# A change to a kernel

A Trainium2 kernel in Tile. Each change is traced through the code before it is run; then its result is given, and at the end why.

## The inputs

From the reference program:

~~~python
D_MODEL = 2048
BATCH = 1
SEQ = 256
DEPTH = 1
CHUNK = 64
HEAD_DIM = 64
D_MIX = D_MODEL
N_HEADS_A = (D_MIX // 2) // HEAD_DIM
N_KV_A = N_HEADS_A // 4
WINDOW = 128
N_PREV_A = WINDOW // CHUNK
N_HEADS_B = (D_MIX // 2) // HEAD_DIM
N_PREV_B = 8
REL_CLIP = 128
N_REL = 2 * REL_CLIP + 1
DA_Q = N_HEADS_A * HEAD_DIM
DA_KV = N_KV_A * HEAD_DIM
DB = N_HEADS_B * HEAD_DIM
D_IN = DA_Q + 2 * DA_KV + 3 * DB
N_GROUPS = 4
EXPERTS_PER_GROUP = 8
N_EXPERTS = N_GROUPS * EXPERTS_PER_GROUP
TOP_K_INNER = 2
D_EXPERT = D_MODEL // 4
EPS = 1e-6
NEG_INF = -1e30
kernel_name = "hybrid_chunk_swa_relbias_hiermoe"
_drawn_inputs = setup_inputs
def setup_inputs(seed: int = 0) -> dict:
    key = jax.random.key(seed)
    ks = jax.random.split(key, 24)
    f32 = jnp.float32
    L = DEPTH
    def nrm(k, shape, s):
        return jax.random.normal(k, shape, f32) * s
    return {
        "x": nrm(ks[0], (BATCH, SEQ, D_MODEL), 1.0),
        "c": nrm(ks[1], (BATCH, D_MODEL), 1.0),
        "w_ada": nrm(ks[2], (L, D_MODEL, 6 * D_MODEL), 0.5 * D_MODEL ** -0.5),
        "b_ada": nrm(ks[3], (L, 6 * D_MODEL), 0.02),
        "g_mix": 1.0 + nrm(ks[4], (L, D_MODEL), 0.02),
        "w_in": nrm(ks[5], (L, D_MODEL, D_IN), D_MODEL ** -0.5),
        "sinks_a": nrm(ks[6], (L, N_HEADS_A), 0.5),
        "rel_bias_b": nrm(ks[7], (L, N_HEADS_B, N_REL), 0.2),
        "g_out_a": 1.0 + nrm(ks[8], (L, DA_Q), 0.02),
        "g_out_b": 1.0 + nrm(ks[9], (L, DB), 0.02),
        "w_out": nrm(ks[10], (L, D_MIX, D_MODEL), D_MIX ** -0.5),
        "g_ffn": 1.0 + nrm(ks[11], (L, D_MODEL), 0.02),
        "w_router_group": nrm(ks[12], (L, D_MODEL, N_GROUPS), D_MODEL ** -0.5),
        "b_router_group": nrm(ks[13], (L, N_GROUPS), 0.01),
        "w_router_expert": nrm(ks[14], (L, D_MODEL, N_EXPERTS), D_MODEL ** -0.5),
        "b_router_expert": nrm(ks[15], (L, N_EXPERTS), 0.01),
        "w_gate": nrm(ks[16], (L, N_EXPERTS, D_MODEL, D_EXPERT), D_MODEL ** -0.5),
        "w_up": nrm(ks[17], (L, N_EXPERTS, D_MODEL, D_EXPERT), D_MODEL ** -0.5),
        "w_down": nrm(ks[18], (L, N_EXPERTS, D_EXPERT, D_MODEL), D_EXPERT ** -0.5),
        "w_ada_final": nrm(ks[19], (D_MODEL, 2 * D_MODEL), 0.5 * D_MODEL ** -0.5),
        "b_ada_final": nrm(ks[20], (2 * D_MODEL,), 0.02),
        "g_final": 1.0 + nrm(ks[21], (D_MODEL,), 0.02),
    }
def setup_inputs(seed=0):
    import zlib
    import numpy as np
    out = dict(_drawn_inputs(seed))
    spreads = {}
    factors = {'g_mix': 7.524,
     'sinks_a': 4.817,
     'rel_bias_b': 2.797,
     'g_out_a': 8.0,
     'g_out_b': 7.481,
     'g_ffn': 5.402,
     'b_router_group': 8.0,
     'b_router_expert': 8.0,
     'g_final': 8.025,
     'b_ada_final': 2.848}
    for name, (base, spread) in spreads.items():
        noise = np.random.default_rng([zlib.crc32(name.encode()), seed]).standard_normal(out[name].shape)
        drawn = base * np.exp(spread * noise) if base else spread * noise
        out[name] = __import__('jax').numpy.asarray(drawn.astype(out[name].dtype))
    for name, factor in factors.items():
        out[name] = (out[name] * factor).astype(out[name].dtype)
    return out
~~~

## The kernel

This version passes the check below. Parts that the changes do not touch are left out, as marked.

~~~python
import math
from contextlib import ExitStack
import concourse.bass as bass
import concourse.tile as tile
from concourse import mybir
from concourse._compat import with_exitstack
from concourse.masks import make_identity
F32 = mybir.dt.float32
I32 = mybir.dt.int32
AF = mybir.ActivationFunctionType
ALU = mybir.AluOpType
AX = mybir.AxisListType
PSUM = bass.MemoryType.PSUM
D = 2048
SEQ = 256
EPS = 1e-6
NA = 16
NB = 16
HD = 64
D_IN = 4608
NG, EPG, NE = 4, 8, 32
FE = 512
REL = 257
UW = 384
SLOTS = 32
NEG = -1e30
RING = 6
VECTOR_TILES = [2, 3, 2, 3, 2, 3, 2, 3, 2, 3, 2, 3, 2, 2, 2, 2, 3, 2, 1, 0]
ROW_ADA, ROW_FIN, ROW_MIX, ROW_FFN, ROW_GFIN, ROW_OA, ROW_OB = 0, 24, 32, 36, 40, 44, 46
class Ring:
    def __init__(self, nc, pool, depth):
        self.nc, self.pool, self.depth = nc, pool, depth
        self.items, self.tiles, self.free = [], [], []
    def add(self, shape, source):
        self.items.append((shape, source))
        self.free.append(False)
        return len(self.items) - 1
    def pump(self):
        while len(self.tiles) < len(self.items):
            i = len(self.tiles)
            if i >= self.depth and not all(self.free[: i - self.depth + 1]):
                return
            shape, source = self.items[i]
            t = self.pool.tile([128, 4096], F32, tag="ring", name=f"ring{i}")[:, 0 : math.prod(shape)]
            if len(shape) == 2:
                v = t.rearrange("p (a b) -> p a b", a=shape[0])
            else:
                v = t.rearrange("p (a b c) -> p a b c", a=shape[0], b=shape[1])
            if isinstance(source, list):
                for n, part in enumerate(source):
                    self.nc.sync.dma_start(out=v[:, :, n, :], in_=part)
            else:
                self.nc.sync.dma_start(out=t.rearrange("p (a b) -> p a b", a=shape[0]), in_=source)
            self.tiles.append(v)
    def get(self, i):
        self.pump()
        return self.tiles[i]
    def release(self, i):
        self.free[i] = True
        self.pump()
@with_exitstack
def block_kernel(ctx: ExitStack, tc: tile.TileContext, a: dict):
    nc = tc.nc
    V, S, G, PE = nc.vector, nc.scalar, nc.gpsimd, nc.tensor
    ctx.enter_context(tc.manual_schedule())
    const = ctx.enter_context(tc.tile_pool(name="const", bufs=1))
    ringp = ctx.enter_context(tc.tile_pool(name="ringp", bufs=RING))
    keep = ctx.enter_context(tc.tile_pool(name="keep", bufs=1))
    small = ctx.enter_context(tc.tile_pool(name="small", bufs=2))
    ring = Ring(nc, ringp, RING)
    ada, fin = a["w_ada"], a["w_ada_final"]
    w_in, w_out = a["w_in"], a["w_out"]
    def rows(w, row, n, col, width):
        return w[row : row + 128 * n, col : col + width].rearrange("(k p) n -> p k n", p=128)
# ... lines 75 to 78 left out
    vec_tiles = []
    for name, w, col in (("gt1", ada, 2 * D), ("sh2", ada, 3 * D), ("sc2", ada, 4 * D), ("gt2", ada, 5 * D), ("scf", fin, D), ("shf", fin, 0)):
        for c in (0,) if name == "shf" else (0, 1024):
            vec_tiles += [((name, c // 512), k, 4, 1024, rows(w, k * 512, 4, col + c, 1024)) for k in range(4)]
# ... lines 83 to 85 left out
    order = []
    for (name, h, src), count in zip(pe_tiles, VECTOR_TILES):
        part = ring.add((8, 512), src)
        extra = [(vn, k, n, ring.add((n, width), vs)) for vn, k, n, width, vs in vec_tiles[:count]]
        del vec_tiles[:count]
        order.append((name, h, part, extra))
    assert not vec_tiles
    shf_tiles = [ring.add((4, 1024), rows(fin, 512 * i, 4, 1024, 1024)) for i in range(4)]
    moe_tiles = []
    for g in range(8):
        e0 = 4 * g
        gu = []
        for J in range(4):
            for w in ("w_gate", "w_up"):
                part = a[w][:, J * 512 : (J + 1) * 512, :].rearrange("e (p j) f -> p e (j f)", j=4)
                gu.append([ring.add((2, 4, 512), part[:, e0 + 2 * h : e0 + 2 * h + 2, :]) for h in range(2)])
        dn = []
        if g < 7:
            for fc in range(4):
                part = a["w_down"][:, fc * 128 : (fc + 1) * 128, :].rearrange("e p n -> p e n")
                dn.append([ring.add((2, 2048), part[:, e0 + 2 * h : e0 + 2 * h + 2, :]) for h in range(2)])
        else:
            wd = a["w_down"][e0 : e0 + 4].rearrange("e (f p) n -> p e f n", p=128)
# ... lines 109 to 115 left out
    big = keep.tile([128, 2, D], F32, name="big")
    crow = big[0:16, 0, 0:128]
    S.dma_start(out=crow, in_=a["c"].rearrange("o (k p) -> (o k) p", p=128))
    x1 = keep.tile([128, 2, D], F32, name="x1")
    nc.sync.dma_start(out=x1, in_=a["x"].rearrange("(t p) n -> p t n", p=128))
    ring.pump()
    pr = const.tile([128, 512], F32, name="pr")
# ... lines 123 to 127 left out
        S.dma_start(out=pr[row : row + n, :], in_=src.rearrange("o (r q) -> (o r) q", q=512))
    U = a["scratch"]
    ident = const.tile([128, 128], F32, name="ident")
    make_identity(nc, ident)
    ones = const.tile([128, 128], F32, name="ones")
    G.memset(ones, 1.0)
    tri = const.tile([128, 128], F32, name="tri")
    G.iota(tri, pattern=[[1, 128]], base=0, channel_multiplier=-1, allow_small_or_imprecise_dtypes=True)
    V.tensor_scalar(tri, tri, 0.0, None, op0=ALU.is_gt)
    absm = const.tile([128, 256], F32, name="absm")
    G.iota(absm, pattern=[[-1, 256]], base=128, channel_multiplier=1, allow_small_or_imprecise_dtypes=True)
# ... lines 139 to 141 left out
    slot = const.tile([128, 128], F32, name="slot")
    G.iota(slot, pattern=[[1, 128]], base=-1000, channel_multiplier=0, allow_small_or_imprecise_dtypes=True)
    first = const.tile([128, 8], F32, name="first")
    G.iota(first, pattern=[[1, 8]], base=-100, channel_multiplier=0, allow_small_or_imprecise_dtypes=True)
    def pick(r, m):
        return ident[:, r : r + 1].to_broadcast([128, m])
    def rsqrt_mean(src, scale, n, name):
        v = small.tile([128, n], F32, tag=f"rv{n}", name=f"rv_{name}")
        V.tensor_scalar(v, src, scale, EPS, op0=ALU.mult, op1=ALU.add)
        l = small.tile([128, n], F32, tag=f"rl{n}", name=f"rl_{name}")
        S.activation(l, v, AF.Sqrt)
        r = keep.tile([128, n], F32, name=f"r_{name}")
        V.reciprocal(r, l)
        V.tensor_tensor(l, r, r, op=ALU.mult)
        V.tensor_tensor(l, l, v, op=ALU.mult)
        V.tensor_scalar(l, l, -0.5, 1.5, op0=ALU.mult, op1=ALU.add)
        V.tensor_tensor(r, r, l, op=ALU.mult)
        return r
    posk = keep.tile([128, 2, NE], F32, name="posk")
    comb = keep.tile([128, 2, NE], F32, name="comb")
    gsc2 = keep.tile([128, 16], F32, name="gsc2")
    sh2c = keep.tile([128, 16], F32, name="sh2c")
    R = {n: keep.tile([128, 512], F32, name=f"R_{n}") for n in ("gt2", "scf", "shf")}
    cact = keep.tile([128, 16], F32, name="cact")
    rounds = keep.tile([1, NE], I32, name="rounds")
    busy = keep.tile([1, 8], I32, name="busy")
    most = keep.tile([1, 1], I32, name="most")
    with ExitStack() as sa:
        pa = sa.enter_context(tc.tile_pool(name="pa", bufs=1))
        pa2 = sa.enter_context(tc.tile_pool(name="pa2", bufs=2))
        ps = sa.enter_context(tc.tile_pool(name="ps", bufs=2, space=PSUM))
        def bank(tag, name, bufs=2):
            return ps.tile([128, 512], F32, tag=tag, name=name, bufs=bufs)
        pc = bank("m", "pc", 1)
        PE.transpose(pc[:, 0:16], crow, ident[0:16, 0:16])
        ce = pa.tile([128, 16], F32, name="ce")
        S.activation(ce, pc[:, 0:16], AF.Exp, scale=-1.0)
        V.tensor_scalar(ce, ce, 1.0, None, op0=ALU.add)
        V.reciprocal(ce, ce)
        V.tensor_tensor(cact, pc[:, 0:16], ce, op=ALU.mult)
        sinks = const.tile([128, NA], F32, name="sinks")
        S.dma_start(out=sinks, in_=a["sinks_a"].broadcast_to([128, NA]))
        wr = const.tile([128, 16, 36], F32, name="wr")
        br = const.tile([1, 36], F32, name="br")
        S.dma_start(out=br[:, 0:4], in_=a["b_router_group"])
        S.dma_start(out=br[:, 4:36], in_=a["b_router_expert"])
        oT = pa.tile([128, 16, SEQ], F32, name="oT")
        stage = oT[:, 0:4, :].rearrange("p k n -> p (k n)")
        for n0, n, w in ((0, 4, "w_router_group"), (4, 32, "w_router_expert")):
            part = stage[:, n0 * 16 : (n0 + n) * 16]
            S.dma_start(out=part.rearrange("p (J jn) -> p J jn", J=4), in_=a[w].rearrange("(J p j) n -> p J (j n)", p=128, j=4))
            G.tensor_copy(wr[:, :, n0 : n0 + n], part.rearrange("p (k n) -> p k n", k=16))
        rel = oT[0:NB, 4:6, :].rearrange("p k n -> p (k n)")
        S.dma_start(out=rel[:, 0:256], in_=a["rel_bias_b"][:, 1:REL])
        G.tensor_copy(rel[:, 256:UW], rel[:, 255:256].to_broadcast([NB, UW - 256]))
        G.dma_start(out=U, in_=rel[:, 0:UW])
        p0 = bank("t", "p0")
        p1 = bank("t", "p1")
        for q in range(4):
            PE.transpose(p0[:, q * 128 : (q + 1) * 128], pr[:, q * 128 : (q + 1) * 128], ident)
        for q in range(4):
            PE.transpose(p1[:, q * 128 : (q + 1) * 128], pr[:, q:512:4], ident)
        def columns(psum, row, n):
            return psum.rearrange("p (q r) -> p r q", q=4)[:, row : row + n, :]
        bmod = pa.tile([128, 2, 4, 4], F32, name="bmod")
        for s in range(2):
            V.tensor_scalar(bmod[:, s], columns(p0, ROW_ADA + 4 * s, 4), float(s), None, op0=ALU.add)
        gmix = pa.tile([128, 4, 4], F32, name="gmix")
        V.tensor_copy(gmix, columns(p0, ROW_MIX, 4))
        gout = pa.tile([128, 4, 4], F32, name="gout")
        V.tensor_copy(gout, columns(p0, ROW_OA, 4))
        gffn = pa.tile([128, 4, 4], F32, name="gffn")
        V.tensor_copy(gffn, columns(p1, ROW_FFN, 4))
        bsh2 = pa.tile([128, 4, 4], F32, name="bsh2")
        V.tensor_copy(bsh2, columns(p1, ROW_ADA + 12, 4))
        bsc2 = pa.tile([128, 4, 4], F32, name="bsc2")
        V.tensor_scalar(bsc2, columns(p1, ROW_ADA + 16, 4), 1.0, None, op0=ALU.add)
        goutc = gout.rearrange("p r q -> p (r q)")
        ss = pa.tile([128, 2], F32, name="ss")
# ... lines 221 to 223 left out
        hT = pa.tile([128, 16, SEQ], F32, name="hT")
        for t in range(2):
            V.tensor_scalar(big[:, t, :], x1[:, t, :], r1[:, t : t + 1], None, op0=ALU.mult)
        oT_flat = oT.rearrange("p k n -> p (k n)")
        def turn_x():
            for k2 in range(8):
                pt = bank(("w", "s")[k2 % 2], f"xt{k2}")
                for kk in range(2):
                    for t in range(2):
                        c = 2 * k2 + kk
                        PE.transpose(pt[:, kk * 256 + t * 128 : kk * 256 + (t + 1) * 128], big[:, t, c * 128 : (c + 1) * 128], ident)
                S.copy(hT[:, 2 * k2 : 2 * k2 + 2, :].rearrange("p k n -> p (k n)"), pt)
        bflat = big.rearrange("p t n -> p (t n)")
        qA = oT[:, 0:8, :]
# ... lines 238 to 241 left out
        for q, (gemv, parts) in enumerate(first_quarters):
            mods = bank("t", f"mods{q}")
            on_vector = gemv[:3] if q else []
            acc = pa2.tile([128, 1024], F32, tag="acc", name=f"acc_first{q}").rearrange("p (s n) -> p s n", s=2) if q else None
            for i, idx in enumerate(gemv):
                w = ring.get(idx)
                for k in range(4):
                    c = cact[:, 4 * i + k : 4 * i + k + 1]
                    if idx not in on_vector:
                        for s in range(2):
                            r = 64 * s + 32 * (k % 2)
                            PE.matmul(
                                mods[r : r + 32, :], lhsT=c.to_broadcast([128, 32]), rhs=w[:, k, s, :],
                                start=i == len(on_vector) and k < 2, stop=i == 3 and k > 1 and not (q and k == 2), skip_group_check=True,
                            )
                    elif i or k:
                        V.scalar_tensor_tensor(acc, w[:, k], c, acc, op0=ALU.mult, op1=ALU.add)
                    else:
                        V.tensor_scalar(acc, w[:, k], c, None, op0=ALU.mult)
                ring.release(idx)
                if q == 0 and i == 1:
# ... lines 263 to 265 left out
            if q:
                for s in range(2):
                    PE.matmul(mods[64 * s : 64 * s + 32, :], lhsT=ones[:, 0:32], rhs=acc[:, s], start=False, stop=True, skip_group_check=True)
            row = oT_flat[:, 2048 + (q % 2) * 512 : 2560 + (q % 2) * 512]
            S.copy(row, mods)
            pt = bank("t", f"mod{q}")
            for c in range(4):
                PE.transpose(pt[:, c * 128 : (c + 1) * 128], row[:, c * 128 : (c + 1) * 128], ident)
            cols = small.tile([128, 2, 4], F32, tag="mod", name=f"mod{q}")
            V.tensor_reduce(cols, pt.rearrange("p (c s h r) -> p s c h r", c=4, s=2, h=2)[:, :, :, :, 0], axis=AX.X, op=ALU.add)
            V.tensor_tensor(cols, cols, bmod[:, :, q, :], op=ALU.add)
            V.tensor_tensor(cols[:, 1, :], cols[:, 1, :], gmix[:, q, :], op=ALU.mult)
            for c in range(4):
                k = 4 * q + c
                if c % 2:
                    S.activation(hT[:, k, :], hT[:, k, :], AF.Identity, bias=cols[:, 0, c : c + 1], scale=cols[:, 1, c : c + 1])
                else:
                    V.tensor_scalar(hT[:, k, :], hT[:, k, :], cols[:, 1, c : c + 1], cols[:, 0, c : c + 1], op0=ALU.mult, op1=ALU.add)
# ... lines 284 to 299 left out
        S.dma_start(out=kS[0:64], in_=kA[64:128])
        S.dma_start(out=kS[64:128], in_=kA[0:64])
        for s in range(4):
            dst = qA[:, 2 * s : 2 * s + 2, :].rearrange("p c n -> p (c n)")
            if s % 2:
                S.activation(dst, early[s], AF.Identity, scale=0.125)
            else:
                V.tensor_scalar(dst, early[s], 0.125, None, op0=ALU.mult)
        V.tensor_copy(vA.rearrange("p t n -> p (t n)"), early_v)
        accs = {}
        hflat = hT.rearrange("p k n -> p (k n)")
        gt1bc = hflat[:, 0:D]
        crt = pa.tile([128, 36], F32, name="crt")
        def vec_step(name, k, n, idx, kk):
            w = ring.get(idx)
            c = n * k + kk
            if c == 0:
                accs[name] = pa2.tile([128, 1024], F32, tag="acc", name=f"acc_{name[0]}{name[1]}")[:, 0 : 4096 // n]
                V.tensor_scalar(accs[name], w[:, 0, :], cact[:, 0:1], None, op0=ALU.mult)
            else:
                V.scalar_tensor_tensor(accs[name], w[:, kk, :], cact[:, c : c + 1], accs[name], op0=ALU.mult, op1=ALU.add)
            if kk == n - 1:
                ring.release(idx)
                if c == 15:
                    later.append([3, lambda: vec_finish(name)])
        def vec_steps(most=99):
            while queue and most and not (queue[0][1] == 0 and queue[0][4] == 0 and len(accs) == 2):
                vec_step(*queue.pop(0))
                most -= 1
        def vec_finish(name):
            acc = accs.pop(name)
            name, lead = name
            pm = bank("m", f"pm_{name}{lead}", 1)
            n = acc.shape[1] // 512
            for J in range(n):
                q = 32 * (lead + J)
                PE.matmul(pm[q : q + 32, :], lhsT=ones[:, 0:32], rhs=acc[:, J * 512 : (J + 1) * 512], start=True, stop=name != "gt1")
                if name == "gt1":
                    PE.matmul(pm[q : q + 32, :], lhsT=pick(ROW_ADA + 8 + lead + J, 32), rhs=pr, start=False, stop=True)
            part = slice(32 * lead, 32 * (lead + n))
            r = R[{"sh2": "scf", "sc2": "shf"}.get(name, name)]
            S.copy(r[part, :], pm[part, :])
            if name in ("sh2", "sc2") and lead:
                later.append([1, lambda: perm_columns(name, r)])
        def perm_columns(name, r):
            pm = bank("m", f"pp_{name}", 1)
            for q in range(4):
                PE.transpose(pm[:, q * 128 : (q + 1) * 128], r[:, q:512:4], ident)
            cols = pm.rearrange("p (q r) -> p r q", q=4)[:, 0:128:32, :]
            if name == "sh2":
                V.tensor_tensor(sh2c.rearrange("p (r q) -> p r q", q=4), cols, bsh2, op=ALU.add)
                later.append([1, router_row])
            else:
                g = gsc2.rearrange("p (r q) -> p r q", q=4)
                V.tensor_tensor(g, cols, bsc2, op=ALU.add)
                V.tensor_tensor(g, g, gffn, op=ALU.mult)
        def spread(r, dst, J):
            pm = bank("m", "pm_bc", 1)
            PE.matmul(pm, lhsT=pick(32 * J, 128), rhs=r, start=True, stop=True)
            S.copy(dst[:, J * 512 : (J + 1) * 512], pm)
        def router_row():
            pm = bank("m", "pm_rr", 1)
            PE.matmul(pm[:, 0:36], lhsT=ones[0:1, 0:128], rhs=br, start=True, stop=False)
            for k in range(16):
                PE.matmul(pm[:, 0:36], lhsT=sh2c[:, k : k + 1].to_broadcast([128, 128]), rhs=wr[:, k, :], start=False, stop=k == 15)
            V.tensor_copy(crt, pm[:, 0:36])
        half = {
            "qB0": oT[:, 8:12, :], "kB1": oT[:, 12:16, :],
            "kB0": bflat[:, 1536:2560].rearrange("p (c n) -> p c n", c=4), "vB0": bflat[:, 2560:3584].rearrange("p (t n) -> p t n", t=2),
            "qB1": pa.tile([128, 4, SEQ], F32, name="qB1"), "vB1": pa.tile([128, 2, 512], F32, name="vB1"),
        }
        sq = {"A": pa.tile([128, SEQ], F32, name="sqA"), "B": pa.tile([128, SEQ], F32, name="sqB")}
        rO = {}
        live = {}
        bias_tiles = {}
        def bias_B(pair):
            bt = pa2.tile([128, 2, 256], F32, tag="biasB", name=f"biasB{pair}")
            src = bass.AP(tensor=U.tensor, offset=U.offset + 2 * pair * UW, ap=[[1, 128], [UW, 2], [1, 256]])
            S.dma_start(out=bt, in_=src)
            G.memset(bt[0:64, :, 0:64], NEG)
            bias_tiles[pair] = bt
        def scores(kind, h):
            if kind == "A":
                b, kv = 64 * (h % 2), h // 4
                q, k = qA[b : b + 64, h // 2, :], (kA if kv % 2 == h % 2 else kS)[b : b + 64, kv // 2, :]
                bias = pa2.tile([128, 256], F32, tag="biasA", name=f"biasA{h}")
                G.tensor_scalar(bias, absm, -(2.0 ** (-8.0 * (h + 1) / NA)), None, op0=ALU.mult)
            else:
                i = h % 8
                b = 64 * (i % 2)
                q, k = half[f"qB{h // 8}"][b : b + 64, i // 2, :], half[f"kB{h // 8}"][b : b + 64, i // 2, :]
                bias = bias_tiles[h // 2][:, h % 2, ::-1]
            sp = bank("s", f"sp{kind}{h}")
            PE.matmul(sp[:, 0:128], lhsT=q[:, 0:128], rhs=k[:, 0:128], start=True, stop=True)
            PE.matmul(sp[:, 128:384], lhsT=q[:, 128:256], rhs=k, start=True, stop=True)
            yield
            st = pa2.tile([128, 384], F32, tag="st", name=f"st{kind}{h}")
            m = small.tile([128, 2], F32, tag="mx", name=f"mx{kind}{h}")
            low = -3e38
            V.tensor_tensor_reduce(st[:, 0:128], sp[:, 0:128], bias[:, 128:256], 1.0, low, ALU.add, ALU.max, m[:, 0:1])
            V.tensor_tensor_reduce(st[:, 128:384], sp[:, 128:384], bias, 1.0, low, ALU.add, ALU.max, m[:, 1:2])
            if kind == "B" and h % 2 and h // 2 < 6:
                bias_B(h // 2 + 2)
            if kind == "A":
                V.tensor_scalar(m, m, sinks[:, h : h + 1], -1.0, op0=ALU.max, op1=ALU.mult)
            else:
                V.tensor_scalar(m, m, -1.0, None, op0=ALU.mult)
            yield
            den = small.tile([128, 2], F32, tag="den", name=f"den{kind}{h}")
            S.activation(st[:, 0:128], st[:, 0:128], AF.Exp, bias=m[:, 0:1], accum_out=den[:, 0:1])
            S.activation(st[:, 128:384], st[:, 128:384], AF.Exp, bias=m[:, 1:2], accum_out=den[:, 1:2])
            if kind == "A":
                es = small.tile([128, 2], F32, tag="es", name=f"es{h}")
                S.activation(es, m, AF.Exp, bias=sinks[:, h : h + 1])
            yield
            if kind == "A":
                V.tensor_tensor(den, den, es, op=ALU.add)
            V.reciprocal(den, den)
            G.tensor_scalar(st[:, 0:128], st[:, 0:128], den[:, 0:1], None, op0=ALU.mult)
            G.tensor_scalar(st[:, 128:384], st[:, 128:384], den[:, 1:2], None, op0=ALU.mult)
            live[kind, h] = st
        def turn(kind, h):
            st = live.pop((kind, h))
            tp = bank("t", f"tp{kind}{h}")
            for i in range(3):
                PE.transpose(tp[:, i * 128 : (i + 1) * 128], st[:, i * 128 : (i + 1) * 128], ident)
            pt = pa2.tile([128, 384], F32, tag="pt", name=f"pt{kind}{h}")
            S.copy(pt, tp[:, 0:384])
            live["T", kind, h] = pt
        def values(kind, h):
            pt = live.pop(("T", kind, h))
            c = h // 2
            b = 64 * (h % 2)
            if h % 2 == 0:
                live["o"] = bank("v", f"op{kind}{c}", 1)
            op = live["o"]
            if kind == "A":
                v, col = vA, (h // 4) * 64
            else:
                v, col = half[f"vB{h // 8}"], (h % 8) * 64
            PE.matmul(op[b : b + 64, 0:256], lhsT=v[:, 0, col : col + 64], rhs=pt[:, 0:256], start=True, stop=False, skip_group_check=True)
            PE.matmul(op[b : b + 64, 128:256], lhsT=v[:, 1, col : col + 64], rhs=pt[:, 256:384], start=False, stop=True, skip_group_check=True)
            if h % 2:
                cc = c + (8 if kind == "B" else 0)
                S.activation(oT[:, cc, :], op[:, 0:256], AF.Identity, scale=goutc[:, cc : cc + 1])
                s = sq[kind]
                if c == 0:
                    S.activation(s, op[:, 0:256], AF.Square)
                else:
                    s2 = pa2.tile([128, SEQ], F32, tag="sq", name=f"sq{kind}{c}", bufs=1)
                    S.activation(s2, op[:, 0:256], AF.Square)
                    G.tensor_tensor(s, s, s2, op=ALU.add)
                if h == 15:
                    later.append([1, lambda: norm_o(kind)])
        def norm_o(kind):
            pm = bank("m", f"pn{kind}", 1)
            for t in range(2):
                PE.matmul(pm[:, t : t + 1], lhsT=sq[kind][:, t * 128 : (t + 1) * 128], rhs=ones[:, 0:1], start=True, stop=True)
            rO[kind] = rsqrt_mean(pm[:, 0:2], 1.0 / 1024, 2, f"o{kind}")
        ready, line, later = [], [], []
        def weave(n=1):
            for item in list(later):
                item[0] -= 1
                if item[0] <= 0:
                    later.remove(item)
                    item[1]()
            if not n:
                return
            batch, ready[:] = ready[:n], ready[n:]
            line.insert(0, batch)
            for depth, step in ((2, values), (1, turn)):
                if len(line) > depth:
                    for item in line[depth]:
                        step(*item)
            heads = [scores(*item) for item in batch]
            while heads:
                heads = [x for x in heads if next(x, "end") is None]
                vec_steps(2)
            del line[3:]
        dest = {"qB0": (half["qB0"], 0.125), "qB1": (half["qB1"], 0.125), "kB0": (half["kB0"], 1.0), "kB1": (half["kB1"], 1.0)}
        open_banks = {}
        def in_step(name, h, idx):
            w = ring.get(idx)
            if h == 0:
                open_banks["b"] = [bank("w", f"pw_{name}{i}") for i in range(2)]
            b = open_banks["b"]
            for s in range(2):
                for k in range(8):
                    kk = 8 * h + k
                    if name[0] == "v":
                        PE.matmul(b[s], lhsT=hT[:, kk, s * 128 : (s + 1) * 128], rhs=w[:, k, :], start=kk == 0, stop=kk == 15)
                    else:
                        for n in range(2):
                            c = 2 * s + n
                            PE.matmul(
# ... lines 495 to 499 left out
                if h == 1:
                    if name[0] == "v":
                        S.copy(half[name][:, s, :], b[s])
                    else:
                        dst, scale = dest[name]
                        S.activation(dst[:, 2 * s : 2 * s + 2, :].rearrange("p c n -> p (c n)"), b[s], AF.Identity, scale=scale)
                weave(2 * s)
                yield
        ss2 = pa.tile([128, 2, 4], F32, name="ss2")
# ... lines 509 to 525 left out
                (G if kind == "A" else V).tensor_tensor(x1[:, t, sl], x1[:, t, sl], dst, op=ALU.add)
# ... lines 527 to 536 left out
        def router_turns(n):
            for c in range(2):
                tp = bank("t", f"x1t{n}{c}")
                hh = hflat[:, D + 1024 + c * 512 : D + 1024 + (c + 1) * 512].rearrange("p (j n) -> p j n", j=2)
                for j in range(2):
                    for t in range(2):
                        f = n * 512
                        PE.transpose(tp[:, j * 256 + t * 128 : j * 256 + (t + 1) * 128], x1[:, t, f + 2 * c + j : f + 512 : 4], ident)
                for j in range(2):
                    kk = 4 * n + 2 * c + j
                    if j:
                        S.activation(hh[:, j, :], tp[:, j * 256 : (j + 1) * 256], AF.Identity, scale=gsc2[:, kk : kk + 1])
                    else:
                        V.tensor_scalar(hh[:, j, :], tp[:, j * 256 : (j + 1) * 256], gsc2[:, kk : kk + 1], None, op0=ALU.mult)
        def router_products(n):
            if n == 0:
                lg["p"] = bank("v", "lg", 1)
            for c in range(2):
                hh = hflat[:, D + 1024 + c * 512 : D + 1024 + (c + 1) * 512].rearrange("p (j n) -> p j n", j=2)
                for j in range(2):
                    kk = 4 * n + 2 * c + j
                    for t in range(2):
                        PE.matmul(
                            lg["p"][:, t * 64 : t * 64 + 36], lhsT=hh[:, j, t * 128 : (t + 1) * 128], rhs=wr[:, kk, :],
                            start=kk == 0 and t == 0, stop=kk == 15, skip_group_check=True,
                        )
# ... lines 563 to 583 left out
        def shift_step(i):
            w = ring.get(shf_tiles[i])
            for k in range(4):
                for J in (2, 3):
                    PE.matmul(
                        shift[32 * J : 32 * J + 32, :], lhsT=cact[:, 4 * i + k : 4 * i + k + 1].to_broadcast([128, 32]),
                        rhs=w[:, k, (J - 2) * 512 : (J - 1) * 512], start=i + k == 0, stop=i + k == 6, skip_group_check=True,
                    )
            ring.release(shf_tiles[i])
# ... lines 593 to 598 left out
        def tmp(shape, name):
            return keep.tile(shape, F32, name=name)
        sst = tmp([128, 2], "sst")
        V.tensor_reduce(sst, ss2, axis=AX.X, op=ALU.add)
        r2 = rsqrt_mean(sst, 1.0 / D, 2, "n2")
        spare_o = oT.rearrange("p k n -> p (k n)")
        L = tmp([128, 2, 36], "L")
# ... lines 606 to 608 left out
        def over(x, n):
            return x.unsqueeze(2).to_broadcast([128, 2, n])
        def one_hot_max(v, n, name):
            m, mask, low = tmp([128, 2], f"{name}m"), tmp([128, 2, n], f"{name}h"), tmp([128, 2], f"{name}l")
            fb = first[:, 0:n].unsqueeze(1).to_broadcast([128, 2, n])
            V.tensor_reduce(m, v, axis=AX.X, op=ALU.max)
            V.tensor_tensor(mask, v, over(m, n), op=ALU.is_equal)
            V.tensor_tensor(mask, mask, fb, op=ALU.mult)
            V.tensor_reduce(low, mask, axis=AX.X, op=ALU.min)
            V.tensor_tensor(mask, fb, over(low, n), op=ALU.is_equal)
            return m, mask
        mg, hg = one_hot_max(gl, 4, "g")
        eg = tmp([128, 2, 4], "eg")
        V.tensor_tensor(eg, gl, over(mg, 4), op=ALU.subtract)
        S.activation(eg, eg, AF.Exp)
        pg = tmp([128, 2], "pg")
        hg8 = hg.unsqueeze(3).to_broadcast([128, 2, 4, 8])
        e4, selm = (spare_o[:, 256 + 64 * i : 320 + 64 * i].rearrange("p (t g e) -> p t g e", t=2, g=4) for i in range(2))
        V.tensor_tensor(e4, el, hg8, op=ALU.mult)
        se = tmp([128, 2, 8], "se")
        V.tensor_reduce(se, e4.rearrange("p t g e -> p t e g"), axis=AX.X, op=ALU.add)
        v1, h1 = one_hot_max(se, 8, "a")
        V.scalar_tensor_tensor(se, h1, -3e38, se, op0=ALU.mult, op1=ALU.add)
        v2, h2 = one_hot_max(se, 8, "b")
        h12 = tmp([128, 2, 8], "h12")
        V.tensor_tensor(h12, h1, h2, op=ALU.add)
        V.tensor_tensor(selm, hg8, h12.unsqueeze(2).to_broadcast([128, 2, 4, 8]), op=ALU.mult)
        sel = selm.rearrange("p t g e -> p t (g e)")
        pp = bank("m", "pp", 1)
        PE.matmul(pp[:, 0:32], lhsT=tri, rhs=sel[:, 0, :], start=True, stop=True)
        PE.matmul(pp[:, 32:64], lhsT=ones, rhs=sel[:, 0, :], start=True, stop=False)
        PE.matmul(pp[:, 32:64], lhsT=tri, rhs=sel[:, 1, :], start=False, stop=True)
        for t in range(2):
            PE.matmul(pp[0:32, 64:96], lhsT=ones[:, 0:32], rhs=sel[:, t, :], start=t == 0, stop=t == 1)
        V.scalar_tensor_tensor(posk.rearrange("p t e -> p (t e)"), sel.rearrange("p t e -> p (t e)"), -1000.0, pp[:, 0:64], op0=ALU.mult, op1=ALU.add)
        cnt = tmp([1, 32], "cnt")
        V.tensor_copy(cnt, pp[0:1, 64:96])
        S.copy(R["shf"][64:128, :], shift[64:128, :])
    pb1 = ctx.enter_context(tc.tile_pool(name="pb1", bufs=1))
    pb = ctx.enter_context(tc.tile_pool(name="pb", bufs=2))
    psb = ctx.enter_context(tc.tile_pool(name="psb", bufs=1, space=PSUM))
    def mbank(tag, name, bufs):
        return psb.tile([128, 512], F32, tag=tag, name=name, bufs=bufs)
    def spread(r, row, dst, js=range(4)):
        for J in js:
            pm = mbank("m", "bc", 2)
            PE.matmul(pm, lhsT=pick(32 * J, 128), rhs=r, start=True, stop=False)
            PE.matmul(pm, lhsT=pick(row + J, 128), rhs=pr, start=False, stop=True)
            S.copy(dst[:, J * 512 : (J + 1) * 512], pm)
    def place(pk, name):
        pt = pb.tile([128, 2, 4, SLOTS], F32, tag="place", name=f"pl_{name}")
        V.tensor_tensor(
            pt, pk.unsqueeze(3).to_broadcast([128, 2, 4, SLOTS]), slot[:, 0:SLOTS].unsqueeze(1).unsqueeze(1).to_broadcast([128, 2, 4, SLOTS]), op=ALU.is_equal
        )
        pn = pb1.tile([128, 2, 128], F32, tag="placen", name=f"pn_{name}")
        for t in range(2):
            V.tensor_scalar(pn[:, t, :], pt[:, t].rearrange("p e c -> p (e c)"), r2[:, t : t + 1], None, op0=ALU.mult)
        return pt, pn
    def gather_part(xg, pn, q, name):
        pm = mbank("m", f"g{q}_{name}", 2)
# ... lines 669 to 675 left out
        for i in range(4):
            kk = 4 * q + i
            if i % 2:
                S.activation(xg[:, kk, :], pm[:, i * 128 : (i + 1) * 128], AF.Identity, bias=sh2c[:, kk : kk + 1], scale=gsc2[:, kk : kk + 1])
            else:
                V.tensor_scalar(
                    xg[:, kk, :], pm[:, i * 128 : (i + 1) * 128], gsc2[:, kk : kk + 1], sh2c[:, kk : kk + 1], op0=ALU.mult, op1=ALU.add
                )
    def gather(pn, name):
        xg = new_xg(name)
        for q in range(4):
            gather_part(xg, pn, q, name)
        return xg
    def new_xg(name):
        return pb.tile([128, 16, 128], F32, tag="xg", name=f"xg_{name}")
    def scatter_matrix(pt, cb, name):
        pw = pb1.tile([128, 2, 4, SLOTS], F32, tag="placew", name=f"pw_{name}")
        V.tensor_tensor(pw, pt, cb.unsqueeze(3).to_broadcast([128, 2, 4, SLOTS]), op=ALU.mult)
        return turned(pw.rearrange("p t e c -> p t (e c)"), name)
    def turned(pw, name, pool=pb):
        pm = mbank("m", f"sm_{name}", 2)
        for t in range(2):
            PE.transpose(pm[:, t * 128 : (t + 1) * 128], pw[:, t, :], ident)
        sm = pool.tile([128, SEQ], F32, tag="smat", name=f"smat_{name}")
        S.copy(sm, pm[:, 0:SEQ])
        return sm
    def gate_up(bankt, xg, w, J):
        for j in range(4):
            kk = 4 * J + j
            for e in range(4):
                PE.matmul(
                    bankt[32 * e : 32 * e + 32, :], lhsT=xg[:, kk, 32 * e : 32 * e + 32], rhs=w[e // 2][:, e % 2, j, :],
                    start=kk == 0, stop=kk == 15, skip_group_check=True,
                )
    def activate(gp, up, name):
        return combined(silu(gp, name), up, name)
    def silu(gp, name):
        act = pb1.tile([128, 512], F32, tag="act", name=f"act_{name}")
        S.activation(act, gp, AF.Exp, scale=-1.0)
        V.tensor_scalar(act, act, 1.0, None, op0=ALU.add)
        V.reciprocal(act, act)
        V.tensor_tensor(act, act, gp, op=ALU.mult)
        return act
    def combined(act, up, name):
        V.tensor_tensor(act, act, up, op=ALU.mult)
        pm = mbank("m", f"at_{name}", 2)
        aT = pb1.tile([128, 4, 128], F32, tag="actT", name=f"actT_{name}")
        for c in range(4):
            PE.transpose(pm[:, c * 128 : (c + 1) * 128], act[:, c * 128 : (c + 1) * 128], ident)
        S.copy(aT.rearrange("p c n -> p (c n)"), pm)
        return aT
    def down(yp, aT, w, fc):
        for n, y in enumerate(yp):
            for e in range(4):
                PE.matmul(
                    y[32 * e : 32 * e + 32, :], lhsT=aT[:, fc, 32 * e : 32 * e + 32], rhs=w(e)[:, n * 512 : (n + 1) * 512],
                    start=fc == 0, stop=fc == 3, skip_group_check=True,
                )
    def gated(yp, ch, name, pool=pb):
        ys = pool.tile([128, 2, 512], F32, tag="ys", name=f"ys_{name}{ch}")
        for n, y in enumerate(yp):
            gate(ys, y, ch, n)
        return ys
    def gate(ys, y, ch, n):
        c = ch * 1024 + n * 512
        V.tensor_tensor(ys[:, n, :], y, gt2bc[:, c : c + 512], op=ALU.mult)
    def scatter(sm, ys, ch, name, last=False, ns=(0, 1)):
        for n in ns:
            for t in range(2):
                pm = mbank("m", f"sc_{name}{ch}{n}{t}", 2)
                PE.matmul(pm, lhsT=sm[:, t * 128 : (t + 1) * 128], rhs=ys[:, n, :], start=True, stop=True)
                c = slice(ch * 1024 + n * 512, ch * 1024 + (n + 1) * 512)
                V.tensor_tensor(x1[:, t, c], x1[:, t, c], pm, op=ALU.add)
                if last:
                    S.activation(rl, x1[:, t, c], AF.Square, accum_out=ss3[:, t, 2 * ch + n : 2 * ch + n + 1])
                    G.tensor_tensor(big[:, t, c], x1[:, t, c], gscf[:, c], op=ALU.mult)
    gt2bc = pb1.tile([128, D], F32, name="gt2bc")
    ss3 = pb1.tile([128, 2, 4], F32, name="ss3")
    pt, pn = place(posk[:, :, 0:4], "g0")
    more = tmp([1, NE], "more")
    V.tensor_scalar(more, cnt, SLOTS + 128.0, None, op0=ALU.is_gt)
    V.scalar_tensor_tensor(more, cnt, float(SLOTS), more, op0=ALU.is_gt, op1=ALU.add)
    V.tensor_copy(rounds, more)
    V.tensor_reduce(cnt[:, 0:8], more.rearrange("p (g e) -> p g e", e=4), axis=AX.X, op=ALU.max)
    V.tensor_copy(busy, cnt[:, 0:8])
    V.tensor_reduce(cnt[:, 8:9], cnt[:, 0:8], axis=AX.X, op=ALU.max)
    V.tensor_copy(most, cnt[:, 8:9])
    V.tensor_reduce(pg, eg, axis=AX.X, op=ALU.add)
    V.reciprocal(pg, pg)
    ex, w1 = tmp([128, 2], "ex"), tmp([128, 2], "w1")
    V.tensor_tensor(ex, v2, v1, op=ALU.subtract)
    S.activation(ex, ex, AF.Exp)
    V.tensor_scalar(w1, ex, 1.0, None, op0=ALU.add)
    V.reciprocal(w1, w1)
    V.tensor_tensor(w1, w1, pg, op=ALU.mult)
    V.tensor_tensor(ex, ex, w1, op=ALU.mult)
    V.tensor_tensor(h1, h1, over(w1, 8), op=ALU.mult)
    V.tensor_tensor(h2, h2, over(ex, 8), op=ALU.mult)
    V.tensor_tensor(h1, h1, h2, op=ALU.add)
    V.tensor_tensor(comb.rearrange("p t (g e) -> p t g e", g=4), hg8, h1.unsqueeze(2).to_broadcast([128, 2, 4, 8]), op=ALU.mult)
    def further_rounds():
        with tc.If(nc.values_load(most[0:1, 0:1], min_val=0, max_val=2) > 0):
            pke = pb1.tile([128, 2], F32, name="pke")
            cbe = pb1.tile([128, 2], F32, name="cbe")
            with tc.For_i(0, 8, 1) as g, tc.If(nc.values_load(busy[0:1, bass.ds(g, 1)], min_val=0, max_val=2) > 0), tc.For_i(g * 4, g * 4 + 4, 1) as e:
                V.tensor_copy(pke, posk[:, :, bass.ds(e, 1)].rearrange("p t o -> p (t o)"))
                V.tensor_copy(cbe, comb[:, :, bass.ds(e, 1)].rearrange("p t o -> p (t o)"))
                V.tensor_scalar(pke, pke, 128.0 - SLOTS, None, op0=ALU.add)
                n_e = nc.values_load(rounds[0:1, bass.ds(e, 1)], min_val=0, max_val=2)
                with tc.For_i(0, n_e, 1) as _:
                    V.tensor_scalar(pke, pke, -128.0, None, op0=ALU.add)
                    pnf = pb1.tile([128, 2, 128], F32, tag="placen", name="pn_f")
                    pwf = pb1.tile([128, 2, 128], F32, tag="placew", name="pw_f")
# ... lines 789 to 794 left out
                    for J in range(4):
                        for w, pbk in (("w_gate", gf), ("w_up", uf)):
                            part = pb.tile([128, 4, 512], F32, tag="spare", name="spare")
                            src = a[w][bass.ds(e, 1), J * 512 : (J + 1) * 512, :].rearrange("o (p j) f -> p o (j f)", j=4)
                            nc.sync.dma_start(out=part.rearrange("p (o j) f -> p o (j f)", o=1), in_=src)
                            for k in range(4):
                                PE.matmul(
                                    pbk, lhsT=xgf[:, 4 * J + k, :], rhs=part[:, k, :],
                                    start=J == 0 and k == 0, stop=J == 3 and k == 3,
                                )
                    aTf = activate(gf, uf, "f")
                    for ch in range(2):
                        ypf = [mbank("y", f"yf{ch}{n}", 4) for n in range(2)]
                        for c2 in range(2):
                            part = pb.tile([128, 2, 1024], F32, tag="spare", name="spare")
                            src = a["w_down"][bass.ds(e, 1), c2 * 256 : (c2 + 1) * 256, ch * 1024 : (ch + 1) * 1024]
                            nc.sync.dma_start(out=part, in_=src.rearrange("o (c p) n -> p (o c) n", p=128))
                            for c in range(2):
                                for n in range(2):
                                    PE.matmul(
                                        ypf[n], lhsT=aTf[:, 2 * c2 + c, :], rhs=part[:, c, n * 512 : (n + 1) * 512],
                                        start=c2 == 0 and c == 0, stop=c2 == 1 and c == 1,
                                    )
                        scatter(smf, gated(ypf, ch, "f", pb1), ch, "f")
    root = pb1.tile([128, 1], F32, name="root")
# ... lines 820 to 822 left out
    def final_scale(b):
        c = slice(b * 512, (b + 1) * 512)
        pm = mbank("m", f"gf{b}", 2)
        PE.matmul(pm, lhsT=pick(ROW_GFIN + b, 128), rhs=pr, start=True, stop=True)
        S.copy(gscf[:, c], pm)
        pm = mbank("m", f"sf{b}", 2)
        PE.matmul(pm, lhsT=pick(32 * b, 128), rhs=R["scf"], start=True, stop=False)
        PE.matmul(pm, lhsT=pick(ROW_FIN + 4 + b, 128), rhs=pr, start=False, stop=True)
        V.scalar_tensor_tensor(gscf[:, c], pm, 1.0, gscf[:, c], op0=ALU.add, op1=ALU.mult)
    after = {}
    for g in range(8):
# ... lines 834 to 845 left out
            def next_place(g=g):
                after["place"] = place(posk[:, :, 4 * g + 4 : 4 * g + 8], f"g{g + 1}")
                after["xg"] = new_xg(f"g{g + 1}")
            def next_gather(q, g=g):
                gather_part(after["xg"], after["place"][1], q, f"g{g + 1}")
# ... lines 851 to 887 left out
        else:
            S.activation(root, ident[:, 0:1], AF.Sqrt)
            rl = pb1.tile([128, 512], F32, tag="act", name="rl")
# ... lines 891 to 904 left out
            ys = pb.tile([128, 2, 512], F32, tag="ys", name="ys_g71")
# ... lines 906 to 914 left out
    sst3 = pb1.tile([128, 2], F32, name="sst3")
    V.tensor_reduce(sst3, ss3, axis=AX.X, op=ALU.add)
# ... lines 917 to 928 left out
    S.dma_start(out=out[:, 1, 1024:D], in_=big[:, 1, 1024:D])
def kernel(**inputs):
# ... lines 931 to 943 left out
    for n, v in host.items():
        a[n] = nc.dram_tensor(n, v.shape, mybir.dt.from_np(v.dtype), kind="ExternalInput").ap()
    a["scratch"] = nc.dram_tensor("scratch", (NB, UW), F32, kind="Internal").ap()
    a["out"] = nc.dram_tensor("out", (SEQ, D), F32, kind="ExternalOutput").ap()
# ... lines 948 to 952 left out
~~~

## The check

Each version is built for the chip and then run in the instruction-level simulator with its race detector on. The run must end, and the outputs must be finite and agree with the reference within bounds. A version can fail by a data race, a semaphore race, a deadlock, NaN or inf, wrong values, a read of memory that it has not written, or a refusal by the build. The simulator fills memory that was never written with NaN and refuses most reads of bytes that still belong to an earlier tile. Tile gives a tile its slot at its first write; tiles of one tag take their slots in the order in which the code first writes them, while other ready work may be reordered; a deadlock over slots is found when the kernel is built.

## Change 1, to the kernel above

~~~diff
--- before.py
+++ after.py
@@ -25,7 +25,7 @@
 SLOTS = 32
 NEG = -1e30
 RING = 6
-VECTOR_TILES = [2, 3, 2, 3, 2, 3, 2, 3, 2, 3, 2, 3, 2, 2, 2, 2, 3, 2, 1, 0]
+VECTOR_TILES = [2, 2, 3, 2, 2, 3, 2, 2, 3, 2, 2, 3, 2, 2, 3, 2, 3, 3, 1, 0]
 ROW_ADA, ROW_FIN, ROW_MIX, ROW_FFN, ROW_GFIN, ROW_OA, ROW_OB = 0, 24, 32, 36, 40, 44, 46
 class Ring:
     def __init__(self, nc, pool, depth):
@@ -360,15 +360,19 @@
         def router_row():
             pm = bank("m", "pm_rr", 1)
             PE.matmul(pm[:, 0:36], lhsT=ones[0:1, 0:128], rhs=br, start=True, stop=False)
-            for k in range(16):
-                PE.matmul(pm[:, 0:36], lhsT=sh2c[:, k : k + 1].to_broadcast([128, 128]), rhs=wr[:, k, :], start=False, stop=k == 15)
+            for i in range(2):
+                part = pa2.tile([128, 384], F32, tag="pt", name=f"rr{i}")
+                each = part[:, 0:288].rearrange("p (k n) -> p k n", k=8)
+                V.tensor_tensor(each, wr[:, 8 * i : 8 * i + 8, :], sh2c[:, 8 * i : 8 * i + 8].unsqueeze(2).to_broadcast([128, 8, 36]), op=ALU.mult)
+                V.tensor_reduce(part[:, 288:324], each.rearrange("p k n -> p n k"), axis=AX.X, op=ALU.add)
+                PE.matmul(pm[:, 0:36], lhsT=ones, rhs=part[:, 288:324], start=False, stop=i == 1)
             V.tensor_copy(crt, pm[:, 0:36])
         half = {
             "qB0": oT[:, 8:12, :], "kB1": oT[:, 12:16, :],
             "kB0": bflat[:, 1536:2560].rearrange("p (c n) -> p c n", c=4), "vB0": bflat[:, 2560:3584].rearrange("p (t n) -> p t n", t=2),
             "qB1": pa.tile([128, 4, SEQ], F32, name="qB1"), "vB1": pa.tile([128, 2, 512], F32, name="vB1"),
         }
-        sq = {"A": pa.tile([128, SEQ], F32, name="sqA"), "B": pa.tile([128, SEQ], F32, name="sqB")}
+        sq = dict.fromkeys("AB", pa.tile([128, SEQ], F32, name="sqs"))
         rO = {}
         live = {}
         bias_tiles = {}
@@ -415,14 +419,15 @@
             if kind == "A":
                 V.tensor_tensor(den, den, es, op=ALU.add)
             V.reciprocal(den, den)
-            G.tensor_scalar(st[:, 0:128], st[:, 0:128], den[:, 0:1], None, op0=ALU.mult)
-            G.tensor_scalar(st[:, 128:384], st[:, 128:384], den[:, 1:2], None, op0=ALU.mult)
-            live[kind, h] = st
+            dg = pa2.tile([128, 2, 128], F32, tag="dg", name=f"dg{kind}{h}")
+            for i in range(2):
+                S.activation(dg[:, i, :], ident, AF.Identity, scale=den[:, i : i + 1])
+            live[kind, h] = st, dg
         def turn(kind, h):
-            st = live.pop((kind, h))
+            st, dg = live.pop((kind, h))
             tp = bank("t", f"tp{kind}{h}")
             for i in range(3):
-                PE.transpose(tp[:, i * 128 : (i + 1) * 128], st[:, i * 128 : (i + 1) * 128], ident)
+                PE.matmul(tp[:, i * 128 : (i + 1) * 128], lhsT=st[:, i * 128 : (i + 1) * 128], rhs=dg[:, min(i, 1), :], start=True, stop=True)
             pt = pa2.tile([128, 384], F32, tag="pt", name=f"pt{kind}{h}")
             S.copy(pt, tp[:, 0:384])
             live["T", kind, h] = pt
@@ -446,7 +451,7 @@
                 if c == 0:
                     S.activation(s, op[:, 0:256], AF.Square)
                 else:
-                    s2 = pa2.tile([128, SEQ], F32, tag="sq", name=f"sq{kind}{c}", bufs=1)
+                    s2 = pa2.tile([128, 384], F32, tag="pt", name=f"sq{kind}{c}")[:, 0:SEQ]
                     S.activation(s2, op[:, 0:256], AF.Square)
                     G.tensor_tensor(s, s, s2, op=ALU.add)
                 if h == 15:
~~~

### Trace

1. The diff, hunk by hunk.
 - `VECTOR_TILES`: a new split of the vector weight tiles over 20 matmul tiles (tag `ring`, depth 6).
 - `router_row`: 16 matmuls become two rounds. Each takes a `[128, 384]` tile from `pa2`, tag `"pt"`, writes columns 0:288 and 288:324, and issues one matmul into `pm_rr`.
 - `sq`: the A and B tiles become one tile `sqs`.
 - `scores`: two GpSimd scalings go. A tile `dg` `[128, 2, 128]` (new tag `"dg"`, 2 slots) gets `ident` scaled by `den`.
 - `turn`: three transposes become three matmuls with `dg` as the moving operand.
 - `values`: `s2` moves from tag `"sq"` (1 slot) to tag `"pt"` (2 slots).

2. Tile counts. `vec_tiles` holds five names with 2 columns and one with 1, times 4 row groups, so 44. The new list gives 5 × 7 = 35 for the first fifteen entries, then 2, 3, 3, 1, 0, total 44, so `assert not vec_tiles` holds. Cumulative sums are 2, 4, 7, 9, 11, 14, 16, 18, 21, 23, 25, 28... against the old 2, 5, 7, 10, 12, 15, 17, 20, 22, 25, 27, 30. The lag is at most 2 tiles. The last `sh2` tile (number 15) lands with entry 6 rather than 6 (old sum 17), so that does not move. The last `sc2` tile (number 23) moves from entry 9 to entry 10. The count closes.

3. Space in `pa`/`pa2`, per partition. `dg` adds 2 × 1024 = 2048 bytes. One `sq` tile removed saves 1024, and the one-slot `"sq"` tag saves 1024. The net is 0. A `pt` tile has 384 columns, and `router_row` uses up to 324 and `s2` uses 256. This closes.

4. Arithmetic of `turn`. The matmul gives `lhsT.T @ rhs`, so out[k, q] = Σp st[p, k]·dg[p, q] = st[q, k]·den[q]. `min(i, 1)` picks `den[:, 0]` for block 0 (query tile 0) and `den[:, 1]` for blocks 1 and 2, as the removed scalings did. The TensorE page of the Trainium skill states the product this way. The operands are SBUF fp32 and the output is PSUM fp32. Each block has `start=True`; the blocks are disjoint and none accumulates afterwards, so clearing bits over the bank harms nothing.

5. Do the `dg` slots suffice? A `weave(2)` emits `values` on `line[2]`, `turn` on `line[1]`, then `scores` on the new batch. The turns read the two old `dg` tiles before the two new ones are first written. `dg` is written in full by two activations over 128 columns, and `den` is written by the reciprocal first. This closes, and `st` follows the same pattern.

6. Is the shared `sq` safe? A's last sum is emitted in `values("A", 15)`, which appends `[1, norm_o("A")]`. That item runs at the start of the next `weave` call. B's first write to `s` is in `values("B", 1)`. With the printed batches of at most two, a batch holding A15 cannot also hold B1, so `norm_o("A")` comes first and reads `sq` before the overwrite. The order in which `ready` is filled lies in lines left out; the printed sizes and `live["o"]` fit A before B. No fault is shown.

7. `s2` in tag `"pt"`. In a steady `weave(2)`, `pt_h` and `pt_{h+1}` are live. `values(h)` and `values(h+1)` emit their matmuls before `s2` is written. `s2` therefore takes the slot of `pt_h`, whose last reader is already ahead of it. Then `turn` writes `pt_{h+2}` in the slot of `pt_{h+1}`, and `pt_{h+3}` waits for the GpSimd add over `s2`, which is also emitted already. No cycle arises here.

8. `router_row` in tag `"pt"`. Who calls it? `perm_columns("sh2", r)` appends `[1, router_row]` to `later`, and `weave` runs `later` items in its first lines, before `line.insert(0, batch)` and before `step(*item)` for `values`. Which `pt` tiles are live then? The previous `weave(2)` made two `turn` calls: `S.copy(pt, tp[:, 0:384])` wrote two tiles, kept under `live["T", kind, h]`. Their only readers are the matmuls in `values`, which come later in the `weave` that is starting, or, if that call is `weave(0)`, in the following one. Both slots of the tag are occupied.

9. Is the pipeline full at that time? The last `sh2` tile comes with entry 6. Each `weave(2)` calls `vec_steps(2)` about four times (three yields and the end), so up to 8 steps or two tiles per `weave(2)`. `vec_finish` comes 3 weaves after the last step, then `perm_columns` one weave later, then `router_row` one weave later. That is roughly entries 8 to 10. A's 16 heads cover eight entries of two, and B's first half is computed by entries 0 to 5 if the order is as named. Heads are therefore turned in every nearby entry, and a batch of two is waiting for `values`. The lines that fill `ready` are left out, but 32 heads over 20 entries leave hardly a gap here.

10. Following the wait. The first write of `rr0` is `V.tensor_tensor(each, ...)`. It needs a `pt` slot, so it waits for the matmuls of `values(h)` to finish reading `pt_h`. On TensorE, `router_row` issues `PE.matmul(pm[:, 0:36], lhsT=ones, rhs=part[:, 288:324], ...)`, which needs `rr0`, and the matmuls of `values(h)` stand behind it. The TensorE page of the Trainium skill says that matmuls start and complete in program order; only weight loads are pulled ahead. So Vector waits for TensorE's later matmul, and TensorE stands at one that waits for Vector.

11. Can reordering break the loop? The kernel enters `tc.manual_schedule()`, which points to engine queues kept in written order. If the scheduler were free to place the `values` matmuls before the router matmul, both slots would come free and the cycle would vanish. The `len(accs) == 2` guard in `vec_steps`, which withholds a third `acc` while two are unfinished, fits an order that is kept as written. The cycle is therefore likely rather than proved.

12. The rest of `router_row`. The sum over k of wr·sh2c, reduced to `[128, 36]`, then ones-transposed, gives the same row on all partitions. `start=True` on the bias matmul and `stop=i == 1` at the end keep one group. Columns 324:384 are never read. Values are correct if it runs.

13. Weighing. The values, the space and the shared `sq` hold on what is printed. The fault is the borrowed `"pt"` tag in `router_row`: two unread `pt` tiles fill both slots while their readers stand behind the router matmul. A slot cycle is found when the kernel is built, so it would be met first. The forecast is a deadlock, with the remaining doubt on how freely the scheduler may reorder TensorE's work.

Verdict before the run: it deadlocks (chance of passing: 24 in 100).

### Result

The version deadlocked.

~~~text
DeadlockException: Deadlock detected!
Tile rr0_1662 (needed by I-1663, InstTensorTensor from kernel.py::366) is waiting for a slot of tag 'pt' of pool 'pa2' (bufs=2); all of that tag's slots are held by ptA14_1589, ptA15_1595.
Tile ring60_1691 (needed by I-1692, InstDMACopy from kernel.py::53) is waiting for a slot of tag 'ring' of pool 'ringp' (bufs=6); all of that tag's slots are held by ring54_1454, ring55_1502, ring56_1566, ring57_1568, ring58_1620, ring59_1641.
If the tiles on a line above must be live at the same time, raise bufs= for their tag or give some of them another tag.
  line 953, in kernel: with tile.TileContext(nc) as tc:
~~~

## Trying a fix

Steps 8 and 10 found this fault: `rr0_1662` is the first router tile, while `ptA14_1589` and `ptA15_1595` are the unread pair filling `pt`. The line holding `ring54_1454` to `ring59_1641` is likely the same stall. `biasA` suits: each `scores` call emits its readers before `weave` ends.

~~~diff
--- before.py
+++ after.py
@@ -361,10 +361,10 @@
             pm = bank("m", "pm_rr", 1)
             PE.matmul(pm[:, 0:36], lhsT=ones[0:1, 0:128], rhs=br, start=True, stop=False)
-            for i in range(2):
-                part = pa2.tile([128, 384], F32, tag="pt", name=f"rr{i}")
-                each = part[:, 0:288].rearrange("p (k n) -> p k n", k=8)
-                V.tensor_tensor(each, wr[:, 8 * i : 8 * i + 8, :], sh2c[:, 8 * i : 8 * i + 8].unsqueeze(2).to_broadcast([128, 8, 36]), op=ALU.mult)
-                V.tensor_reduce(part[:, 288:324], each.rearrange("p k n -> p n k"), axis=AX.X, op=ALU.add)
-                PE.matmul(pm[:, 0:36], lhsT=ones, rhs=part[:, 288:324], start=False, stop=i == 1)
+            for i, m in ((0, 6), (6, 6), (12, 4)):
+                part = pa2.tile([128, 256], F32, tag="biasA", name=f"rr{i}")
+                each = part[:, 0 : 36 * m].rearrange("p (k n) -> p k n", k=m)
+                V.tensor_tensor(each, wr[:, i : i + m, :], sh2c[:, i : i + m].unsqueeze(2).to_broadcast([128, m, 36]), op=ALU.mult)
+                V.tensor_reduce(part[:, 216:252], each.rearrange("p k n -> p n k"), axis=AX.X, op=ALU.add)
+                PE.matmul(pm[:, 0:36], lhsT=ones, rhs=part[:, 216:252], start=False, stop=i == 12)
             V.tensor_copy(crt, pm[:, 0:36])
         half = {
~~~

The router tiles no longer wait for a `pt` slot. Six columns of `wr` need 216 products and 36 sums, 252 of the 256 columns of a `biasA` tile, so the pool does not grow. The 6, 6 and 4 cover all 16, and the third tile waits only for the first one's matmul, already emitted. `s2` enters `pt` after its readers. The remaining risk is a second fault behind the first, in the shared `sqs` or in left-out lines. Chance of passing: 87 in 100.

The patched version passed the check.

The passing run confirms that moving the router tiles off `pt` removes the deadlock, and the `ring` line went with it, as the cause held likely. The patch cures the fault for the check; it was not run on a chip. It gives up two rounds for three, with one more matmul, and ties the router tiles to the `biasA` slots. The new tile split, `sqs` and `s2` in `pt` passed alongside, none tested alone.

## Why change 1 failed

Under a kept issue order, a tile's first write must not wait for readers that stand, in one engine's queue, behind an instruction which itself needs that tile. The rule follows from Tile giving a slot at the first write and from `tc.manual_schedule()` keeping the engine queues in written order.

Before the change `router_row` took no rotating SBUF tile: it multiplied `sh2c` by `wr` directly on TensorE, so nothing in it depended on a matmul of `values`.

On a chip. The build stops while the instructions are being ordered, so no program exists and nothing reaches a chip.

The trace in hindsight. The trace's forecast was right. Steps 8 and 10 decided it, and both hold. The message also settles the doubt of step 11, how freely TensorE's work may be reordered: the build did not move the `values` matmuls ahead. Step 9 rested on left-out lines for how `ready` is filled and on a rough entry count, and step 6 rested on the order A before B. The patched version keeps the shared `sqs` and `s2` in `pt`, and it passed.

To carry over. When a deferred callback borrows a rotating tag under a kept issue order, list the tiles of that tag still unread where the callback runs. If they fill `bufs` and their readers stand in an engine's queue behind an instruction of the callback that needs the borrowed tile, the build finds a cycle.
